# A change to a kernel

A Trainium2 kernel in Tile for eight cores. Each change is traced through the code before it is run; then its result is given, and at the end why.

## The inputs

From the reference program:

~~~python
D_MODEL = 1024
BATCH = 1
SEQ = 256
DEPTH = 2
GRID_W = 64
CTX_LEN = 256
HEAD_DIM = 64
RET_HEADS = 4
RET_DK = 64
RET_DV = 128
RET_CHUNK = 128
NA_HEADS = 8
NA_ROWS = 8
NA_COLS = 16
GQA_Q_HEADS = 8
GQA_KV_HEADS = 2
GQA_GROUP = GQA_Q_HEADS // GQA_KV_HEADS
Q_BLOCK = 128
D_FF = 4 * D_MODEL
ROPE_BASE = 10000.0
NORM_EPS = 1e-6
NEG_INF = -1e30
RET_QK_W = RET_HEADS * RET_DK
RET_V_W = RET_HEADS * RET_DV
NA_W = NA_HEADS * HEAD_DIM
GQA_Q_W = GQA_Q_HEADS * HEAD_DIM
GQA_KV_W = GQA_KV_HEADS * HEAD_DIM
SPLIT_SIZES = (RET_QK_W, RET_QK_W, RET_V_W, RET_V_W, NA_W, NA_W, NA_W,
               GQA_Q_W, GQA_KV_W, GQA_KV_W, D_MODEL, D_MODEL, D_MODEL)
SPLIT_POINTS = tuple(int(v) for v in np.cumsum(SPLIT_SIZES)[:-1])
IN_W = int(sum(SPLIT_SIZES))
kernel_name = "hybrid_retention_natten_gqa_dit_block"
_drawn_inputs = setup_float32
def setup_float32(seed: int = 0) -> dict:
    key = jax.random.key(0)
    ks = jax.random.split(key, 24)
    f32 = jnp.float32
    d = D_MODEL
    def nrm(k, shape, scale):
        return jax.random.normal(k, shape, f32) * scale
    decay_base = jnp.log(2.0 ** (5.0 + jnp.arange(RET_HEADS, dtype=f32)) - 1.0)
    return {
        "x": nrm(ks[0], (BATCH, SEQ, d), 1.0),
        "c": nrm(ks[1], (BATCH, d), 1.0),
        "ctx": nrm(ks[2], (BATCH, CTX_LEN, d), 1.0),
        "c_ctx": nrm(ks[3], (d,), 1.0),
        "w_mod": nrm(ks[4], (DEPTH, d, 6 * d), 0.5 * d ** -0.5),
        "b_mod": nrm(ks[5], (DEPTH, 6 * d), 0.02),
        "g_pre_mix": 1.0 + nrm(ks[6], (DEPTH, d), 0.1),
        "g_post_mix": 1.0 + nrm(ks[7], (DEPTH, d), 0.1),
        "g_pre_mlp": 1.0 + nrm(ks[8], (DEPTH, d), 0.1),
        "g_post_mlp": 1.0 + nrm(ks[9], (DEPTH, d), 0.1),
        "w_in": nrm(ks[10], (DEPTH, d, IN_W), d ** -0.5),
        "ret_decay_logit": decay_base + nrm(ks[11], (DEPTH, 2, RET_HEADS), 0.1),
        "na_rel_bias": nrm(ks[12], (DEPTH, NA_HEADS, 2 * NA_ROWS - 1, 2 * NA_COLS - 1), 0.1),
        "gqa_q_norm": 1.0 + nrm(ks[13], (DEPTH, HEAD_DIM), 0.1),
        "gqa_k_norm": 1.0 + nrm(ks[14], (DEPTH, HEAD_DIM), 0.1),
        "w_br_ret": nrm(ks[15], (DEPTH, RET_V_W, d), RET_V_W ** -0.5),
        "w_br_na": nrm(ks[16], (DEPTH, NA_W, d), NA_W ** -0.5),
        "w_br_gqa": nrm(ks[17], (DEPTH, GQA_Q_W, d), GQA_Q_W ** -0.5),
        "w_out": nrm(ks[18], (DEPTH, d, d), d ** -0.5),
        "w_mlp_in": nrm(ks[19], (DEPTH, d, D_FF), d ** -0.5),
        "w_mlp_out": nrm(ks[20], (DEPTH, D_FF, d), D_FF ** -0.5),
    }
def setup_float32(seed=0):
    import zlib
    import numpy as np
    out = dict(_drawn_inputs(seed))
    spreads = {}
    factors = {'na_rel_bias': 8.0, 'gqa_q_norm': 8.0, 'gqa_k_norm': 8.0}
    for name, (base, spread) in spreads.items():
        noise = np.random.default_rng([zlib.crc32(name.encode()), seed]).standard_normal(out[name].shape)
        drawn = base * np.exp(spread * noise) if base else spread * noise
        out[name] = __import__('jax').numpy.asarray(drawn.astype(out[name].dtype))
    for name, factor in factors.items():
        out[name] = (out[name] * factor).astype(out[name].dtype)
    return out
def setup_inputs():
    return {k: jnp.asarray(v).astype(jnp.bfloat16) for k, v in setup_float32(0).items()}
~~~

## The kernel

This version passes the check below.

~~~python
import numpy as np
import ml_dtypes
import concourse.bass as bass
from concourse import mybir
BF = mybir.dt.bfloat16
F32 = mybir.dt.float32
FH = mybir.dt.float16
A = mybir.AluOpType
AF = mybir.ActivationFunctionType
AX = mybir.AxisListType
G8 = [list(range(8))]
ALL = ("core_a", "core_b", "hbm")
EPS = 1e-6
def input_shard_spec():
    return {
        "na_rel_bias": (None, ALL, None, None),
        "ret_decay_logit": (None, None, ("core_a", "core_b")),
        "w_br_ret": (None, None, ALL),
        "w_br_na": (None, None, ALL),
        "w_br_gqa": (None, None, ALL),
        "w_mlp_in": (None, None, ALL),
        "w_mlp_out": (None, ALL, None),
    }
def _consts():
    c = {}
    t = np.arange(256)
    inv = 10000.0 ** (-np.arange(16, dtype=np.float64) / 16)
    pos = np.stack([t // 64, t % 64], -1).astype(np.float64)
    ang = pos[:, :, None] * inv
    cos, sin = np.cos(ang), np.sin(ang)
    cf = np.stack([cos, cos], 2).reshape(256, 64)
    sf = np.stack([sin, -sin], 2).reshape(256, 64)
    def tab(a):
        return a.reshape(2, 128, 64).transpose(1, 0, 2).reshape(128, -1)
    c["rope"] = np.concatenate([tab(cf), tab(sf)], 1).astype(np.float32)
    p = np.arange(128)
    i = np.arange(256)
    ex = []
    for f in (lambda i, j: np.maximum(i - j, 0), lambda i, j: np.maximum(j - i, 0),
              lambda i, j: 256 + i - j, lambda i, j: 256 - i + j):
        m = np.stack([f(i[None, :], (kt * 128 + p)[:, None]) for kt in range(2)], 1)
        ex.append(m.reshape(128, 512))
    c["dexp"] = np.concatenate(ex, 1).astype(np.float16)
    qc = 63 - (p % 64)
    cs = np.clip(qc - 8, 0, 48)
    kc = np.arange(64)
    inw = (kc[None] >= cs[:, None]) & (kc[None] < cs[:, None] + 16)
    c["mask"] = np.where(np.broadcast_to(inw[:, None], (128, 4, 64)), 0.0, -1e30).reshape(128, 256).astype(ml_dtypes.bfloat16)
    ident = np.eye(128)
    flip = np.zeros((128, 128))
    for b in range(2):
        for q in range(64):
            flip[b * 64 + 63 - q, b * 64 + q] = 1
    c["idf"] = np.concatenate([ident, flip, np.ones((128, 128))], 1).astype(ml_dtypes.bfloat16)
    c["idh"] = np.eye(128).astype(np.float16)
    kind = np.zeros((8, 128, 2))
    kind[:4, :, 0] = 1
    kind[4:, :, 1] = 1
    c["kind"] = kind.astype(np.float32)
    return c
def kernel(tc, ins, outs):
    nc = tc.nc
    C = {k: nc.inline_tensor(v, name="cst_" + k) for k, v in _consts().items()}
    pid = nc.sync.partition_id()
    nc.scalar.preload_act_table_set("natural_log_exp_and_others")
    def after(dmas, inst):
        for d in (dmas if isinstance(dmas, list) else [dmas]):
            tc.add_manual_dep(d.ins, inst.ins.name, mybir.DependencyInfo(mybir.DependencyClass.Sync, mybir.DependencyReason.DATA), reason="load order")
    def order(inst, prev):
        tc.add_manual_dep(inst.ins, prev.ins.name, mybir.DependencyInfo(mybir.DependencyClass.NoSync, mybir.DependencyReason.DATA), reason="issue order")
    chain = []
    def wl(d, depth=2):
        if len(chain) >= depth:
            after(d, chain[-depth])
        chain.append(d)
        return d
    out = outs[0]
    from contextlib import ExitStack
    with ExitStack() as es:
        con = es.enter_context(tc.sbuf_pool(name="con", bufs=1))
        wp = es.enter_context(tc.sbuf_pool(name="wp", bufs=1))
        wk = es.enter_context(tc.sbuf_pool(name="wk", bufs=1))
        lp = es.enter_context(tc.sbuf_pool(name="lp", bufs=2))
        pp = es.enter_context(tc.psum_pool(name="pp", bufs=1))
        def sb(pool, shape, dt, name, tag=None, bufs=None):
            kw = {}
            if bufs:
                kw["bufs"] = bufs
            return pool.tile(shape, dt, name=name, tag=tag or name, **kw)
        def psS(name):
            return pp.tile([128, 512], F32, name=name, tag="PS", bufs=4)
        def psP(name):
            return pp.tile([128, 512], F32, name=name, tag="PS", bufs=4)
        def psT(name, dt=BF):
            return pp.tile([128, 8, 128], dt, name=name, tag="T", bufs=2)
        def psO(name):
            return pp.tile([128, 512], F32, name=name, tag="O", bufs=2)
        cc_in = sb(con, [128, 2, 8], BF, "cc_in")
        nc.sync.dma_start(out=cc_in[:, 0], in_=ins["c"][0].rearrange("(p k) -> p k", k=8))
        nc.scalar.dma_start(out=cc_in[:, 1], in_=ins["c_ctx"].rearrange("(p k) -> p k", k=8))
        idf = sb(con, [128, 3, 128], BF, "idf")
        identh_ = sb(con, [128, 128], FH, "idh")
        ident, flip, ones, identh = idf[:, 0, :], idf[:, 1, :], idf[:, 2, :], identh_[:]
        def load_wmod0(l):
            w = sb(wp, [128, 8, 768], BF, f"wmod{l}", tag="wmod")
            v = ins["w_mod"][l].rearrange("(p k) n -> p k n", k=8)
            for h in range(2):
                wl(nc.sync.dma_start(out=w[:, 4 * h:4 * h + 4, 0:256], in_=v[:, 4 * h:4 * h + 4, bass.ds(pid * 256, 256)]), 3)
            return w
        def load_wmod1(l):
            w = wmod[l]
            v = ins["w_mod"][l].rearrange("(p k) n -> p k n", k=8)
            for h in range(4):
                wl(nc.sync.dma_start(out=w[:, 2 * h:2 * h + 2, 256:768], in_=v[:, 2 * h:2 * h + 2, bass.ds(pid * 512 + 2048, 512)]), 4)
        def load_vecs(l, eng):
            vr = sb(con, [80, 128], BF, f"vr{l}")
            eng.dma_start(out=vr[0:48], in_=ins["b_mod"][l].rearrange("(k p) -> k p", p=128))
            for n, nm in enumerate(("g_pre_mix", "g_post_mix", "g_pre_mlp", "g_post_mlp")):
                eng.dma_start(out=vr[48 + 8 * n:56 + 8 * n], in_=ins[nm][l].rearrange("(k p) -> k p", p=128))
            return vr
        H64 = lambda e: bass.ds(e, 64)
        def load_win(l, dep=None):
            w = sb(wp, [128, 8, 704], BF, f"win{l}", tag="win")
            wg = sb(wp, [128, 8, 384], BF, f"wing{l}", tag="wing")
            v = ins["w_in"][l].rearrange("(k p) n -> p k n", p=128)
            o_rq, o_rk, o_rv, o_rg, o_nq, o_nk, o_nv, o_gq, o_gk, o_gv, o_g = (
                0, 256, 512, 1024, 1536, 2048, 2560, 3072, 3584, 3712, 3840)
            kv = (pid // 4) * 64
            rh = (pid // 2) * 64
            own = pid * 64
            oth = (pid // 2) * 128 + (1 - (pid % 2)) * 64
            offs = [kv + o_gk, rh + o_rk, own + o_nk, own + o_nv, kv + o_gv, own + o_rv, oth + o_rv,
                    own + o_gq, rh + o_rq, own + o_nq, own + o_rg]
            for n, e in enumerate(offs):
                d_ = wl(nc.sync.dma_start(out=w[:, :, n * 64:n * 64 + 64], in_=v[:, :, H64(e)]), 4)
                if dep is not None:
                    after(d_, dep)
            def gates(dep=None):
                for n in range(3):
                    d_ = wl(nc.sync.dma_start(out=wg[:, :, n * 128:128 + n * 128], in_=v[:, :, bass.ds(pid * 128 + (o_g + n * 1024), 128)]), 3)
                    if dep is not None:
                        after(d_, dep)
            return (w, wg), gates
        def load_wbr(l):
            w = sb(wp, [128, 3, 4, 128], BF, f"wbr{l}", tag="wbr", bufs=2)
            for n, nm in enumerate(("w_br_ret", "w_br_na", "w_br_gqa")):
                wl(nc.sync.dma_start(out=w[:, n], in_=ins[nm][l].rearrange("(p i) n -> p i n", i=4)), 4)
            return w
        def load_wout(l):
            w = sb(wp, [128, 8, 1024], BF, f"wout{l}", tag="wout")
            v = ins["w_out"][l].rearrange("(k p) n -> p k n", p=128)
            for h in range(8):
                wl(nc.sync.dma_start(out=w[:, h], in_=v[:, h]), 4)
            return w
        def load_w1(l):
            w1 = sb(wp, [128, 8, 512], BF, f"w1_{l}", tag="w1")
            v = ins["w_mlp_in"][l].rearrange("(k p) n -> p k n", p=128)
            for h in range(4):
                wl(nc.sync.dma_start(out=w1[:, 2 * h:2 * h + 2], in_=v[:, 2 * h:2 * h + 2]), 4)
            return w1
        def load_w2(l):
            w2 = sb(wp, [128, 4, 1024], BF, f"w2_{l}", tag="w2")
            v = ins["w_mlp_out"][l].rearrange("(k p) n -> p k n", p=128)
            for h in range(4):
                wl(nc.sync.dma_start(out=w2[:, h], in_=v[:, h]), 4)
            return w2
        wmod = {0: load_wmod0(0)}
        xt = []
        xin = sb(wk, [128, 4, 1024], BF, "xin", tag="part")
        for t in range(4):
            x_ = xin[:, t]
            src = ins["x"] if t < 2 else ins["ctx"]
            wl(nc.sync.dma_start(out=x_, in_=src[0, (t % 2) * 128:(t % 2) * 128 + 128, :]), 8)
            xt.append(x_)
        nc.scalar.dma_start(out=identh_[:], in_=C["idh"][:, :])
        nc.scalar.dma_start(out=idf[:].rearrange("p a b -> p (a b)"), in_=C["idf"][:, :])
        vr = {0: load_vecs(0, nc.gpsimd)}
        rope = sb(con, [128, 2, 2, 64], F32, "rope")
        bias_raw, gains, zlg = {}, {}, {}
        def load_small(l):
            br = sb(con, [128, 2, 256], BF, f"braw{l}")
            for r in range(4):
                s_ = bass.AP(ins["na_rel_bias"], l * 465 + (7 - r) * 31 - 48, [[1, 64], [31, 4], [1, 64]])
                nc.sync.dma_start(out=br[(r % 2) * 64:(r % 2) * 64 + 64, r // 2, :].rearrange("p (i k) -> p i k", i=4), in_=s_)
            bias_raw[l] = br
        def load_gz(l, eng):
            gn = sb(con, [128, 2, 64], BF, f"gain{l}")
            for n, nm in enumerate(("gqa_k_norm", "gqa_q_norm")):
                eng.dma_start(out=gn[:, n], in_=bass.AP(ins[nm], l * 64, [[0, 128], [1, 64]]))
            gains[l] = gn
            z = sb(con, [128, 2], BF, f"z{l}")
            eng.dma_start(out=z[:], in_=bass.AP(ins["ret_decay_logit"], l * 2, [[0, 128], [1, 2]]))
            zlg[l] = z
        epsc = sb(con, [128, 1], F32, "epsc")
        nc.vector.memset(epsc[:], EPS)
        ln8 = sb(con, [128, 1], F32, "ln8")
        nc.vector.memset(ln8[:], float(np.log(0.125)))
        onec = sb(con, [128, 1], F32, "onec")
        nc.vector.memset(onec[:], 1.0)
        def rsqrt(dst, src, n, b=None):
            nc.scalar.activation(dst, src, AF.Ln, bias=epsc[0:dst.shape[0]], scale=1.0 / n)
            if b is None:
                nc.scalar.activation(dst, dst, AF.Exp, scale=-0.5)
            else:
                nc.scalar.activation(dst, dst, AF.Exp, scale=-0.5, bias=b)
        def sigmoid_(dst, src, tmp, eng):
            nc.scalar.activation(tmp, src, AF.Exp, scale=-1.0)
            eng.tensor_scalar(tmp, tmp, 1e18, 1.0, op0=A.min, op1=A.add)
            nc.scalar.activation(tmp, tmp, AF.Ln)
            nc.scalar.activation(dst, tmp, AF.Exp, scale=-1.0)
        ccf = cc_in[:].rearrange("p a b -> p (a b)")
        sg = sb(con, [128, 16], F32, "sg")
        sgt = sb(con, [128, 16], F32, "sgt")
        silT = sb(con, [128, 2, 8], BF, "silT")
        sigmoid_(sg[:], ccf, sgt[:], nc.vector)
        nc.vector.tensor_tensor(out=silT[:].rearrange("p a b -> p (a b)"), in0=sg[:], in1=ccf, op=A.mult)
        def ag(dst, src, pat, n=16, form="repeat", stream=None):
            with tc.collective(replica_groups=G8, shared_outs=[dst], sems=1) as cc:
                cc.remote_dma_broadcast_einops(dst, src, remote_sem=cc.sems[0], **{form: pat})
                cc.wait_inc(cc.sems[0], 16, acquire=[dst])
        mod = {}
        vTs = {}
        def mod_compute(l, parts, prev=None, defer=False):
            blocks = list(range(0 if 0 in parts else 2, 6 if 1 in parts else 2))
            nb = len(blocks)
            mp = psO(f"modps{l}{parts[0]}")
            for n, j in enumerate(blocks):
                for k in range(8):
                    o_ = nc.tensor.matmul(mp[:, 2 * n:2 * n + 2], wmod[l][:, k, j * 128:j * 128 + 128], silT[:, :, k], start=(k == 0), stop=(k == 7))
                    if prev is not None and n == 0 and k == 0:
                        order(o_, prev)
            mo = sb(con, [128, 2 * nb], F32, f"mo{l}{parts[0]}")
            cp = nc.vector.tensor_copy(mo[:], mp[:, 0:2 * nb])
            mg = sb(con, [128, 8, 2 * nb], F32, f"mg{l}{parts[0]}")
            if defer:
                return lambda: mod_finish(l, parts, mo, mg)
            mod_finish(l, parts, mo, mg)
            return cp
        def mod_finish(l, parts, mo, mg):
            ag(mg[:], mo[:], "R p c -> S p R c")
            if 0 in parts:
                vp = psT(f"vps{l}")
                nc.tensor.transpose(vp[:, 0, 0:80], vr[l][:], ident[0:80, 0:80])
                vT = sb(con, [128, 80], F32, f"vT{l}")
                nc.vector.tensor_copy(vT[:], vp[:, 0, 0:80])
                vTs[l] = vT
            vT = vTs[l]
            gv = lambda n: vT[:, 48 + 8 * n:56 + 8 * n].unsqueeze(2).broadcast_to([128, 8, 2])
            for part in parts:
                nv = 16 if part == 0 else 32
                m = sb(con, [128, nv, 2], F32, f"mod{l}{part}")
                b0 = 0 if part == 0 else 16
                c0 = 0 if part == 0 or len(parts) == 1 else 4
                nj = 2 if part == 0 else 4
                for j in range(nj):
                    nc.vector.tensor_tensor(out=m[:].rearrange("p (r j) c -> p r j c", r=8)[:, :, j, :], in0=mg[:, :, c0 + 2 * j:c0 + 2 * j + 2],
                                            in1=vT[:, b0:b0 + nv].rearrange("p (r j) -> p r j", r=8)[:, :, j:j + 1].broadcast_to([128, 8, 2]), op=A.add)
                for v, n in (((1, 0),) if part == 0 else ((4, 2),)):
                    s_ = m[:, 8 * v - b0:8 * v - b0 + 8, :]
                    nc.vector.scalar_tensor_tensor(s_, s_, 1.0, gv(n), op0=A.add, op1=A.mult)
                for v, n in (() if part == 0 else ((2, 1), (5, 3))):
                    s_ = m[:, 8 * v - b0:8 * v - b0 + 8, :]
                    nc.vector.tensor_tensor(out=s_, in0=s_, in1=gv(n), op=A.mult)
                if part == 1 or l == 1:
                    ms = sb(con, [128, nv], F32, f"ms{l}{part}")
                    nc.vector.tensor_scalar(ms[:], m[:, :, 0], kind[:, 0:1], None, op0=A.mult)
                    nc.vector.scalar_tensor_tensor(ms[:], m[:, :, 1], kind[:, 1:2], ms[:], op0=A.mult, op1=A.add)
                    mod[l, part, "own"] = ms
                mod[l, part] = m
        cp0 = mod_compute(0, (0,))
        W_, win0_gates = load_win(0)
        win = {0: W_}
        wl(nc.sync.dma_start(out=rope[:].rearrange("p a b c -> p (a b c)"), in_=C["rope"][:, :]))
        load_gz(0, nc.sync)
        load_small(0)
        mask = sb(con, [128, 256], BF, "mask")
        nc.sync.dma_start(out=mask[:], in_=C["mask"][:, :])
        dexp = sb(con, [128, 4, 512], mybir.dt.float16, "dexp")
        wl(nc.sync.dma_start(out=dexp[:].rearrange("p a b -> p (a b)"), in_=C["dexp"][:, :]))
        kind = sb(con, [128, 2], F32, "kind")
        nc.sync.dma_start(out=kind[:], in_=C["kind"][bass.ds(pid, 1)].rearrange("a p k -> p (a k)"))
        win0_gates()
        load_wmod1(0)
        xo = sb(wk, [64, 2, 1024], BF, "xo", tag="uT")
        nc.sync.dma_start(out=xo[:, 0], in_=ins["x"][0, bass.ds((pid % 4) * 64, 64), :])
        nc.sync.dma_start(out=xo[:, 1], in_=ins["ctx"][0, bass.ds((pid % 4) * 64, 64), :])
        wbr = {0: load_wbr(0)}
        wout = {0: load_wout(0)}
        w12 = {0: (load_w1(0), load_w2(0))}
        vr[1] = load_vecs(1, nc.sync)
        load_small(1)
        load_gz(1, nc.sync)
        hT0 = sb(wk, [128, 8, 512], FH, "hT0", tag="hT", bufs=2)
        xT = sb(wk, [128, 8, 512], FH, "xT", tag="rv")
        junk = sb(wk, [128, 1024], BF, "junk", tag="x1b")
        junk2 = sb(wk, [128, 1024], BF, "junk2", tag="pt")
        xs = sb(con, [128, 4], F32, "xs")
        xr = sb(con, [128, 4], F32, "xr")
        for t in range(4):
            if t % 2 == 0:
                nc.scalar.activation(junk[:], xt[t], AF.Square, accum_out=xs[:, t:t + 1])
            else:
                nc.vector.scalar_tensor_tensor(junk2[:], xt[t], 1.0, xt[t], op0=A.mult, op1=A.mult, accum_out=xs[:, t:t + 1])
            rsqrt(xr[:, t:t + 1], xs[:, t:t + 1], 1024)
            xh = sb(lp, [128, 1024], FH, f"xh{t}", tag="xh")
            nc.vector.tensor_scalar(xh[:], xt[t], xr[:, t:t + 1], None, op0=A.mult)
            tp = psT(f"xtp{t}", FH)
            for k in range(8):
                nc.tensor.transpose(tp[:, k, :], xh[:, k * 128:k * 128 + 128], identh)
            if t % 2 == 0:
                nc.vector.tensor_copy(xT[:, :, t * 128:t * 128 + 128], tp[:])
            else:
                nc.scalar.copy(xT[:, :, t * 128:t * 128 + 128], tp[:])
        for kd in range(2):
            for k in range(8):
                eng = nc.vector
                eng.tensor_scalar(hT0[:, k, kd * 256:kd * 256 + 256],
                                  xT[:, k, kd * 256:kd * 256 + 256],
                                  mod[0, 0][:, 8 + k, kd:kd + 1], mod[0, 0][:, k, kd:kd + 1], op0=A.mult, op1=A.add)
        xres = sb(wk, [128, 8, 64], F32, "xres0")
        def residual0(prev):
            xf = sb(wk, [64, 1024], BF, "xf", tag="xo2")
            o_ = nc.vector.tensor_scalar(xf[:], xo[:, 0], kind[0:64, 0:1], None, op0=A.mult)
            nc.vector.scalar_tensor_tensor(xf[:], xo[:, 1], kind[0:64, 1:2], xf[:], op0=A.mult, op1=A.add)
            tp = psT("xotp")
            for k in range(8):
                nc.tensor.transpose(tp[:, k, 0:64], xf[:, k * 128:k * 128 + 128], ident[0:64, 0:64])
            nc.vector.tensor_copy(xres[:], tp[:, :, 0:64])
            order(o_, prev)
        def post_norm(zps, n, G, xr_, nm):
            sq = sb(wk, [128, 8, n], BF, f"sq{nm}", tag="sq")
            nc.scalar.activation(sq[:], zps, AF.Square)
            t_ = sb(wk, [128, 8, n], F32, f"pt{nm}", tag="pt")
            nc.vector.tensor_tensor(out=t_[:], in0=zps, in1=G.unsqueeze(2).broadcast_to([128, 8, n]), op=A.mult)
            sp = psO(f"ssq{nm}")
            for k in range(8):
                nc.tensor.matmul(sp[:, 0:n], ones, sq[:, k, :], start=(k == 0), stop=(k == 7))
            rs = sb(wk, [128, n], F32, f"rs{nm}", tag="rs")
            rsqrt(rs[:], sp[:, 0:n], 1024)
            xn = sb(wk, [128, 8, n], F32, f"xn{nm}", tag="xn", bufs=2)
            for h in range(2):
                hs = slice(4 * h, 4 * h + 4)
                nc.vector.tensor_tensor(out=t_[:, hs], in0=t_[:, hs], in1=rs[:].unsqueeze(1).broadcast_to([128, 4, n]), op=A.mult)
                nc.vector.tensor_tensor(out=xn[:, hs], in0=t_[:, hs], in1=xr_[:, hs], op=A.add)
            return xn
        def pre_norm(xn, n, Am, Bm, nm):
            sq = sb(wk, [128, 8, n], BF, f"sq2{nm}", tag="sq")
            t_ = sb(wk, [128, 8, n], F32, f"pt2{nm}", tag="pt")
            sp = psO(f"ssq2{nm}")
            for h in range(2):
                hs = slice(4 * h, 4 * h + 4)
                nc.scalar.activation(sq[:, hs], xn[:, hs], AF.Square)
                nc.vector.tensor_tensor(out=t_[:, hs], in0=xn[:, hs], in1=Am[:, hs].unsqueeze(2).broadcast_to([128, 4, n]), op=A.mult)
                for k in range(4 * h, 4 * h + 4):
                    nc.tensor.matmul(sp[:, 0:n], ones, sq[:, k, :], start=(k == 0), stop=(k == 7))
            rs = sb(wk, [128, n], F32, f"rs2{nm}", tag="rs")
            rsqrt(rs[:], sp[:, 0:n], 1024)
            ho = sb(wk, [128, 8, n], FH, f"ho{nm}", tag="ho", bufs=2)
            for h in range(2):
                hs = slice(4 * h, 4 * h + 4)
                nc.vector.tensor_tensor(out=t_[:, hs], in0=t_[:, hs], in1=rs[:].unsqueeze(1).broadcast_to([128, 4, n]), op=A.mult)
                nc.vector.tensor_tensor(out=ho[:, hs], in0=t_[:, hs], in1=Bm[:, hs].unsqueeze(2).broadcast_to([128, 4, n]), op=A.add)
            return ho
        def ag2(dst, src, pat, halves, form="repeat"):
            with tc.collective(replica_groups=G8, shared_outs=[dst[:]], sems=halves[0]) as cc:
                for h in range(halves[0]):
                    cc.remote_dma_broadcast_einops(halves[1](dst, h), halves[2](src, h), remote_sem=cc.sems[h], **{form: pat})
                for h in range(halves[0]):
                    cc.wait_inc(cc.sems[h], 16, acquire=[halves[1](dst, h)])
        def layer(l, hT, xres):
            last = l == 1
            ntq = 2 if last else 4
            NT = ntq * 128
            W, Wg = win[l]
            if l == 0:
                hmv = lambda k, n: hT[:, k, 0:n]
            else:
                hmv = lambda k, n: hT[:, 0:n // 64, k, :]
            def proj(o, t, k, w, **kw):
                if l == 0:
                    return nc.tensor.matmul(o, hT[:, k, t * 128:t * 128 + 128], w, **kw)
                else:
                    for hf in range(2):
                        r = nc.tensor.matmul(o[hf * 64:hf * 64 + 64], hT[:, 2 * t + hf, k, :], w, **kw)
                    return r
            rt = sb(wk, [128, 2, 2, 2, 2, 64], F32, f"rt{l}", tag="rt")
            for cs in range(2):
                for a in range(2):
                    nc.gpsimd.tensor_tensor(out=rt[:, cs, :, a, 0, :], in0=rope[:, cs], in1=gains[l][:, a, :].unsqueeze(1).broadcast_to([128, 2, 64]), op=A.mult)
                    nc.gpsimd.tensor_copy(rt[:, cs, :, a, 1, :], rope[:, cs])
            b8 = sb(wk, [128, 2, 256], BF, f"b8{l}", tag="b8")
            for t in range(2):
                nc.vector.tensor_tensor(out=b8[:, t], in0=bias_raw[l][:, t], in1=mask[:], op=A.add)
            vt = sb(wk, [128, 4, 256], BF, f"vt{l}", tag="vt")
            pT = sb(wk, [128, 2, 512], FH, f"pT{l}", tag="pT")
            nT = sb(wk, [64, 2, 512], FH, f"nT{l}", tag="nT")
            rgs = sb(wk, [128, 4, 64], F32, f"rgs{l}", tag="rgs")
            first = None
            for a in range(2):
                for t in range(4 if a == 0 else ntq):
                    nw, c0 = (448, 0) if a == 0 else (256, 448)
                    pj = psP(f"pj{l}{t}{a}")
                    for k in range(8):
                        i_ = proj(pj[:, 0:nw], t, k, W[:, k, c0:c0 + nw], start=(k == 0), stop=(k == 7))
                        first = first or i_
                    st = sb(lp, [128, 1], F32, f"st{l}{t}{a}", tag="st")
                    rstd = sb(lp, [128, 1], F32, f"rst{l}{t}{a}", tag="rst")
                    jk = sb(lp, [128, 64], F32, f"jk{l}{t}{a}", tag="jk")
                    nc.scalar.activation(jk[:], pj[:, 0:64], AF.Square, accum_out=st[:])
                    rsqrt(rstd[:], st[:], 64, ln8[:] if a else None)
                    tk = sb(lp, [128, 3, 64], FH, f"tk{l}{t}{a}", tag="tk")
                    nc.scalar.activation(tk[:, 2, :], pj[:, 128:192], AF.Copy, scale=0.125 if a else 1.0)
                    if a == 0:
                        nc.scalar.copy(vt[:, t], pj[:, 192:448])
                    else:
                        nc.scalar.copy(rgs[:, t, :], pj[:, 192:256])
                    if t < 2:
                        t1 = sb(lp, [128, 2, 64], F32, f"t1{l}{t}{a}", tag="t1")
                        u = sb(lp, [128, 2, 64], F32, f"u{l}{t}{a}", tag="u")
                        w_ = sb(lp, [128, 2, 64], F32, f"w{l}{t}{a}", tag="w")
                        x4 = pj[:, 0:128].rearrange("p (g d) -> p g d", g=2)
                        nc.vector.tensor_tensor(out=t1[:], in0=x4, in1=rt[:, 0, t, a], op=A.mult)
                        nc.vector.tensor_tensor(out=u[:], in0=x4, in1=rt[:, 1, t, a], op=A.mult)
                        sv = lambda T: T[:].rearrange("p g (x s f) -> p (g x) s f", s=2, f=16)
                        for s in range(2):
                            nc.vector.tensor_tensor(out=sv(w_)[:, :, s, :], in0=sv(t1)[:, :, s, :], in1=sv(u)[:, :, 1 - s, :], op=A.add)
                        nc.vector.tensor_scalar(tk[:, 0, :], w_[:, 0, :], rstd[:], None, op0=A.mult)
                        nc.vector.tensor_copy(tk[:, 1, :], w_[:, 1, :])
                    else:
                        nc.vector.scalar_tensor_tensor(tk[:, 0, :], pj[:, 0:64], rstd[:], gains[l][:, a, :], op0=A.mult, op1=A.mult)
                        nc.vector.tensor_copy(tk[:, 1, :], pj[:, 64:128])
                    tp = psT(f"qkT{l}{t}{a}", FH)
                    nc.tensor.transpose(tp[:, 0, :], tk[:, 0:2, :].rearrange("p a b -> p (a b)"), identh)
                    nc.tensor.transpose(tp[0:64, 1, :], tk[:, 2, :], identh)
                    tok = slice(t * 128, t * 128 + 128)
                    nc.vector.tensor_copy(pT[:, a, tok], tp[:, 0, :])
                    nc.scalar.copy(nT[:, a, tok], tp[0:64, 1, :])
            zt = sb(lp, [128, 2], F32, f"zt{l}", tag="zt")
            za = sb(lp, [128, 2], F32, f"za{l}", tag="za")
            nc.vector.tensor_scalar(za[:], zlg[l][:], -1.0, None, op0=A.mult)
            nc.vector.tensor_tensor(out=za[:], in0=za[:], in1=zlg[l][:], op=A.max)
            nc.scalar.activation(zt[:], za[:], AF.Exp, scale=-1.0)
            lg = sb(lp, [128, 2], F32, f"lg{l}", tag="lg")
            nc.scalar.activation(lg[:], zt[:], AF.Ln, bias=onec[:])
            nc.vector.tensor_scalar(za[:], zlg[l][:], 0.0, None, op0=A.min)
            nc.vector.tensor_tensor(out=lg[:], in0=za[:], in1=lg[:], op=A.subtract)
            dtmp = sb(wk, [128, 512], F32, f"dtmp{l}", tag="acc")
            dtm2 = sb(wk, [128, 512], F32, f"dtm2{l}", tag="tm")
            D = sb(wk, [128, 2, 2, 256], F32, f"D{l}", tag="D")
            Df = D[:].rearrange("p a b c -> p a (b c)")
            nc.vector.tensor_scalar(dtmp[:], dexp[:, 0], lg[:, 0:1], None, op0=A.mult)
            nc.vector.scalar_tensor_tensor(dtmp[:], dexp[:, 1], lg[:, 1:2], dtmp[:], op0=A.mult, op1=A.add)
            nc.scalar.activation(Df[:, 0], dtmp[:], AF.Exp, bias=ln8[:])
            nc.scalar.activation(dtmp[:], dexp[:, 2], AF.Exp, scale=lg[:, 0:1], bias=ln8[:])
            nc.scalar.activation(dtm2[:], dexp[:, 3], AF.Exp, scale=lg[:, 1:2], bias=ln8[:])
            nc.gpsimd.tensor_tensor(out=Df[:, 1], in0=dtmp[:], in1=dtm2[:], op=A.add)
            rsg = sb(wk, [128, 4, 64], F32, f"rsg{l}", tag="rsg")
            rtmp = sb(wk, [128, 4, 64], F32, f"rtmp{l}", tag="rtmp")
            sigmoid_(rsg[:, 0:ntq], rgs[:, 0:ntq], rtmp[:, 0:ntq], nc.vector)
            nc.gpsimd.tensor_tensor(out=rsg[:, 0:ntq], in0=rsg[:, 0:ntq], in1=rgs[:, 0:ntq], op=A.mult)
            sig = sb(wk, [128, 3, 512], BF, f"sig{l}", tag="sig")
            yT0 = sb(wk, [64, 512], BF, f"yT0{l}", tag="yT0")
            yT12 = sb(wk, [128, 512], BF, f"yT12{l}", tag="yT12")
            steps = {}
            def at(n, f):
                steps.setdefault(n, []).append(f)
            class Item:
                pass
            def softmax_item(n, t, b):
                it = Item()
                nk = 512 if t < 2 else 256
                k0 = 512 - nk
                n4 = nk // 128
                qs = slice(t * 128, t * 128 + 128)
                qT, kT, vc = (nT[:, 1, qs], nT[:, 0, k0:512], 0) if b == 1 else (pT[0:64, 1, qs], pT[0:64, 0, k0:512], 64)
                def scores():
                    it.S = psS(f"S{l}{t}{b}")
                    wb = b == 1 and t < 2
                    nc.tensor.matmul(it.S[:, 0:nk], qT, kT, start=True, stop=not wb)
                    if wb:
                        nc.tensor.matmul(it.S[:, 0:256], flip, b8[:, t], start=False, stop=True)
                def expo():
                    it.mx = sb(lp, [128, 1], F32, f"mx{l}{t}{b}", tag="mx", bufs=4)
                    nc.vector.reduce_max(it.mx[:], it.S[:, 0:nk], axis=AX.X, negate=True)
                    it.P = sb(lp, [128, 512], FH, f"Pm{l}{t}{b}", tag="Pm", bufs=3)
                    it.rs = sb(lp, [128, 1], F32, f"rsum{l}{t}{b}", tag="rsum", bufs=4)
                    nc.scalar.activation(it.P[:, 0:nk], it.S[:, 0:nk], AF.Exp, bias=it.mx[:], accum_out=it.rs[:])
                def norm():
                    nc.vector.reciprocal(it.rs[:], it.rs[:])
                    nc.vector.tensor_scalar(it.P[:, 0:nk], it.P[:, 0:nk], it.rs[:], None, op0=A.mult)
                def transp():
                    it.T = psT(f"PT{l}{t}{b}", FH)
                    for kt in range(n4):
                        nc.tensor.transpose(it.T[:, kt, :], it.P[:, kt * 128:kt * 128 + 128], identh)
                def tcopy():
                    it.PT = sb(lp, [128, 4, 128], FH, f"PTs{l}{t}{b}", tag="PTs", bufs=3)
                    if b == 1:
                        nc.vector.tensor_copy(it.PT[:, 0:n4], it.T[:, 0:n4])
                    else:
                        nc.scalar.copy(it.PT[:, 0:n4], it.T[:, 0:n4])
                def pv():
                    if b == 2:
                        Ot[t] = psO(f"O{l}{t}")
                    o = Ot[t][0:64, 0:128] if b == 2 else Ot[t][64:128, 0:128]
                    for kt in range(n4):
                        nc.tensor.matmul(o, vt[:, kt + k0 // 128, vc:vc + 64], it.PT[:, kt, :], start=(kt == 0), stop=(kt == n4 - 1))
                def ocopy():
                    nc.vector.tensor_copy(yT12[:, qs], Ot[t][:, 0:128])
                at(n, scores)
                at(n + 2, transp)
                at(n + 3, pv)
                at(n, expo)
                at(n + 2, tcopy)
                if b == 1:
                    at(n + 3, ocopy)
                at(n + 1, norm)
            Ot = {}
            R = Item()
            R.W = {}
            def ret_scores(qk, kp):
                S = psS(f"RS{l}{qk}{kp}")
                for j in range(2):
                    kt = kp * 2 + j
                    nc.tensor.matmul(S[:, j * 256:j * 256 + 256], pT[64:128, 0, kt * 128:kt * 128 + 128], pT[64:128, 1, qk * 256:qk * 256 + 256], start=True, stop=True)
                if qk not in R.W:
                    R.W[qk] = sb(lp, [128, 4, 256], BF, f"Wt{l}{qk}", tag="Wt")
                dd = Df[:, 1] if (qk == 0 and kp == 1) else Df[:, 0]
                nc.vector.tensor_tensor(out=R.W[qk][:, 2 * kp:2 * kp + 2].rearrange("p a b -> p (a b)"), in0=S[:], in1=dd, op=A.mult)
            R.O, R.ro, R.yr = {}, {}, {}
            def ret_pv(qk):
                R.O[qk] = psO(f"RO{l}{qk}")
                kts = range(0 if qk == 0 else 2, 4)
                for t2 in range(2):
                    for kt in kts:
                        nc.tensor.matmul(R.O[qk][:, t2 * 128:t2 * 128 + 128], R.W[qk][:, kt, t2 * 128:t2 * 128 + 128], vt[:, kt, 128:256], start=(kt == kts[0]), stop=(kt == 3))
                so = sb(lp, [128, 2], F32, f"so{l}{qk}", tag="so")
                for t2 in range(2):
                    jk2 = sb(lp, [128, 128], F32, f"jk2{l}{qk}{t2}", tag="jk2")
                    nc.scalar.activation(jk2[:], R.O[qk][:, t2 * 128:t2 * 128 + 128], AF.Square, accum_out=so[:, t2:t2 + 1])
                R.ro[qk] = sb(lp, [128, 2], F32, f"ro{l}{qk}", tag="ro")
                rsqrt(R.ro[qk][:], so[:], 128)
            def ret_gate(qk):
                R.yr[qk] = sb(lp, [128, 2, 64], BF, f"yr{l}{qk}", tag="yr")
                for t2 in range(2):
                    nc.vector.scalar_tensor_tensor(R.yr[qk][:, t2], R.O[qk][:, t2 * 128:t2 * 128 + 64], R.ro[qk][:, t2:t2 + 1], rsg[:, qk * 2 + t2, :], op0=A.mult, op1=A.mult)
            def ret_T(qk):
                tp = psT(f"yrT{l}{qk}")
                for t2 in range(2):
                    nc.tensor.transpose(tp[0:64, t2, :], R.yr[qk][:, t2, :], ident)
                nc.scalar.copy(yT0[:, qk * 256:qk * 256 + 256], tp[0:64, 0:2, :].rearrange("p a b -> p (a b)"))
            G = {}
            def gate_mm(b, k0, k1):
                if k0 == 0:
                    G[b] = psP(f"gp{l}{b}")
                for k in range(k0, k1):
                    R.last = nc.tensor.matmul(G[b][:, 0:NT], Wg[:, k, b * 128:128 + b * 128], hmv(k, NT), start=(k == 0), stop=(k == 7))
            gts = {}
            def gate_1(b):
                gts[b] = sb(lp, [128, 512], F32, f"gt{l}{b}", tag="gt")
                nc.scalar.activation(gts[b][:, 0:NT], G[b][:, 0:NT], AF.Exp, scale=-1.0)
            def gate_2(b):
                nc.vector.tensor_scalar(gts[b][:, 0:NT], gts[b][:, 0:NT], 1e18, 1.0, op0=A.min, op1=A.add)
            def gate_3(b):
                nc.scalar.activation(gts[b][:, 0:NT], gts[b][:, 0:NT], AF.Ln)
            def gate_4(b):
                nc.scalar.activation(sig[:, b, 0:NT], gts[b][:, 0:NT], AF.Exp, scale=-1.0)
            n = 0
            for t in range(ntq):
                for b in (2, 1):
                    softmax_item(n, t, b)
                    n += 1
            at(1, lambda: ret_scores(0, 0))
            at(2, lambda: ret_scores(0, 1))
            at(4, lambda: ret_pv(0))
            at(5, lambda: ret_gate(0))
            at(6, lambda: ret_T(0))
            if l == 0:
                at(3, lambda: ret_scores(1, 1))
                at(6, lambda: ret_pv(1))
                at(7, lambda: ret_gate(1))
                at(8, lambda: ret_T(1))
                mf = []
                at(3, lambda: mf.append(mod_compute(0, (1,), defer=True)))
            nst = n + 3 if l == 0 else n + 3
            per = 24 // (9 if l == 0 else 6)
            for c in range(0, 24, 2):
                at(c // per + 1, lambda c=c: gate_mm(c // 8, c % 8, c % 8 + 2))
            for b in range(3):
                e = (b * 8 + 6) // per + 1
                at(e + 1, lambda b=b: gate_1(b))
                at(e + 2, lambda b=b: gate_2(b))
                at(e + 2, lambda b=b: gate_3(b))
                at(e + 2, lambda b=b: gate_4(b))
            rank = {"scores": 0, "transp": 1, "pv": 2, "tcopy": 4, "expo": 5, "norm": 7, "ocopy": 6}
            EN = mybir.EngineType
            with tc.manual_schedule(engines={EN.PE, EN.Activation, EN.DVE}):
                for n in sorted(steps):
                    for f in sorted(steps[n], key=lambda f: rank.get(f.__name__, 3)):
                        f()
            if l == 0:
                mf[0]()
                residual0(R.last)
            if l == 0:
                wmod[1] = load_wmod0(1)
                load_wmod1(1)
            if l == 1:
                w12[1] = (load_w1(1), load_w2(1))
            ysrc = [lambda i: yT0[i::4, 0:NT], lambda i: yT12[64 + i:128:4, 0:NT], lambda i: yT12[i:64:4, 0:NT]]
            yA = [sb(wk, [128, 4, 512], BF, f"yA{l}{b}", tag=f"yA{b}") for b in range(3)]
            with tc.collective(replica_groups=G8, shared_outs=[y_[:] for y_ in yA], sems=3) as cc:
                for b in (0, 2, 1):
                    for i in range(4):
                        cc.remote_dma_broadcast_einops(yA[b][:, i, 0:NT], ysrc[b](i), remote_sem=cc.sems[b], repeat="R p f -> S (R p) f")
                for b in (0, 2, 1):
                    cc.wait_inc(cc.sems[b], 64, acquire=[yA[b][:]])
            y2 = sb(wk, [128, 512], BF, f"y2{l}", tag="y2")
            acc = sb(wk, [128, 512], F32, f"acc{l}", tag="acc")
            tm = sb(wk, [128, 512], F32, f"tm{l}", tag="tm")
            for n, b in enumerate((0, 2, 1)):
                bp = psP(f"bp{l}{b}")
                for i in range(4):
                    i_ = nc.tensor.matmul(bp[:, 0:NT], wbr[l][:, b, i, :], yA[b][:, i, 0:NT], start=(i == 0), stop=(i == 3))
                d = acc if n == 0 else tm
                nc.vector.tensor_tensor(out=d[:, 0:NT], in0=bp[:, 0:NT], in1=sig[:, b, 0:NT], op=A.mult)
                if n:
                    o_ = y2 if n == 2 else acc
                    nc.vector.tensor_tensor(out=o_[:, 0:NT], in0=acc[:, 0:NT], in1=tm[:, 0:NT], op=A.add)
            nt = NT // 8
            yx = sb(wk, [128, 8, 64], BF, f"yx{l}", tag="yx")
            ag(yx[:, :, 0:nt], y2[:, 0:NT].rearrange("p (s t) -> p s t", t=nt), "R p S t -> S p R t", form="rearrange")
            zp = psS(f"zp{l}")
            zv = zp[:, 0:8 * nt].rearrange("p (m t) -> p m t", t=nt)
            for m in range(8):
                for k in range(8):
                    i_ = nc.tensor.matmul(zv[:, m, :], wout[l][:, k, m * 128:m * 128 + 128], yx[:, k, 0:nt], start=(k == 0), stop=(k == 7))
                    if l == 0 and m == 0 and k == 0:
                        win[1], win1_gates = load_win(1, i_)
            if l == 0:
                msv = lambda v: mod[0, 1, "own"][:, 8 * v - 16:8 * v - 8]
            else:
                msv = lambda v: mod[1, 1][:, 8 * v - 16:8 * v - 8, 0]
            xn = post_norm(zv, nt, msv(2), xres, f"a{l}")
            ho = pre_norm(xn, nt, msv(4), msv(3), f"a{l}")
            h2 = sb(wk, [128, 8, 8, nt], FH, f"h2{l}", tag="hT", bufs=2)
            nh = 2 - l
            kh = 8 // nh
            ag2(h2, ho, "R p k t -> S p R k t", (nh, lambda x, h: x[:, :, kh * h:kh * h + kh, :], lambda x, h: x[:, kh * h:kh * h + kh, :]))
            w1, w2 = w12[l]
            uT = sb(wk, [128, 4, 512], BF, f"uT{l}", tag="uT")
            ups = [psP(f"up{l}{m}") for m in range(4)]
            for hh in range(nh):
                for m in range(4):
                    for k in range(kh * hh, kh * hh + kh):
                        i_ = nc.tensor.matmul(ups[m][:, 0:NT], w1[:, k, m * 128:m * 128 + 128], h2[:, :, k, :], start=(k == 0), stop=(k == 7))
            if l == 0:
                win1_gates(i_)
                wbr[1] = load_wbr(1)
                wout[1] = load_wout(1)
            for m in range(4):
                up = ups[m]
                ru = sb(lp, [128, 512], BF, f"ru{l}{m}", tag="ru")
                nc.scalar.activation(ru[:, 0:NT], up[:, 0:NT], AF.Relu)
                nc.vector.tensor_tensor(out=uT[:, m, 0:NT], in0=ru[:, 0:NT], in1=ru[:, 0:NT], op=A.mult)
            if l == 0:
                mod_compute(1, (0, 1))
            part = sb(wk, [128, 8, 8, nt], BF, f"part{l}", tag="part")
            for m in range(8):
                mp = psP(f"mp{l}{m}")
                for k in range(4):
                    nc.tensor.matmul(mp[:, 0:NT], w2[:, k, m * 128:m * 128 + 128], uT[:, k, 0:NT], start=(k == 0), stop=(k == 3))
                src = mp[:, 0:NT].rearrange("p (s t) -> p s t", t=nt)
                if m % 2:
                    nc.vector.tensor_copy(part[:, :, m, :], src)
                else:
                    nc.scalar.copy(part[:, :, m, :], src)
            rv = sb(wk, [128, 8, 8, nt], BF, f"rv{l}", tag="rv")
            ag2(rv, part, "R p S m t -> S p R m t", (nh, lambda x, h: x[:, :, kh * h:kh * h + kh, :], lambda x, h: x[:, :, kh * h:kh * h + kh, :]), form="rearrange")
            zp2 = psS(f"zq{l}")
            for hh in range(nh):
                for r in range(8):
                    nc.tensor.matmul(zp2[:, hh * kh * nt:(hh * kh + kh) * nt], ident, rv[:, r, hh * kh:hh * kh + kh].rearrange("p m t -> p (m t)"), start=(r == 0), stop=(r == 7))
            zv2 = zp2[:, 0:8 * nt].rearrange("p (m t) -> p m t", t=nt)
            return post_norm(zv2, nt, msv(5), xn, f"b{l}")
        x1 = layer(0, hT0, xres)
        m1l = mod[1, 0, "own"]
        h1 = pre_norm(x1, 64, m1l[:, 8:16], m1l[:, 0:8], "h1")
        hT1 = sb(wk, [128, 8, 8, 64], FH, "hT1", tag="hT", bufs=2)
        ag2(hT1, h1, "R p k t -> S p R k t", (2, lambda x, h: x[:, :, 4 * h:4 * h + 4, :], lambda x, h: x[:, 4 * h:4 * h + 4, :]))
        x1b = sb(wk, [128, 8, 64], BF, "x1b")
        nc.gpsimd.tensor_copy(x1b[:], x1[:])
        x1g = sb(wk, [128, 8, 8, 64], BF, "x1g", tag="rv")
        ag(x1g[:], x1b[:], "R p k t -> S p R k t")
        xr1 = sb(wk, [128, 8, 32], BF, "xr1")
        nc.sync.dma_start(out=xr1[:], in_=x1g[:, bass.ds(pid // 2, 1), :, bass.ds((pid % 2) * 32, 32)].rearrange("p a k t -> p (a k) t"))
        x2 = layer(1, hT1, xr1)
        x2b = sb(wk, [128, 8, 32], BF, "x2b")
        nc.vector.tensor_copy(x2b[:], x2[:])
        tp = psT("otp")
        for k in range(8):
            nc.tensor.transpose(tp[0:32, k, :], x2b[:, k, :], ident)
        xo2 = sb(wk, [32, 1024], BF, "xo2")
        nc.vector.tensor_copy(xo2[:], tp[0:32].rearrange("p k f -> p (k f)"))
        og = sb(wk, [128, 2, 1024], BF, "og", tag="uT")
        with tc.collective(replica_groups=G8, shared_outs=[og[:]], sems=1) as cc:
            for i in range(2):
                cc.remote_dma_broadcast_einops(og[:, i, :], xo2[i::2, :], remote_sem=cc.sems[0], repeat="R p f -> S (R p) f")
            cc.wait_inc(cc.sems[0], 32, acquire=[og[:]])
        nc.sync.dma_start(out=out[0].rearrange("(p i) f -> p i f", i=2), in_=og[:])
~~~

## The check

Each version is built for the chip and then run in the instruction-level simulator with its race detector on. The run must end, and the outputs must be finite and agree with the reference within bounds. A version can fail by a data race, a semaphore race, a deadlock, NaN or inf, wrong values, a read of memory that it has not written, or a refusal by the build. The simulator fills memory that was never written with NaN and refuses most reads of bytes that still belong to an earlier tile. Tile gives a tile its slot at its first write; tiles of one tag take their slots in the order in which the code first writes them, while other ready work may be reordered; a deadlock over slots is found when the kernel is built.

## Change 1, to the kernel above

~~~diff
--- before.py
+++ after.py
@@ -479,9 +479,10 @@
                     nc.tensor.matmul(it.S[:, 0:nk], qT, kT, start=True, stop=not wb)
                     if wb:
                         nc.tensor.matmul(it.S[:, 0:256], flip, b8[:, t], start=False, stop=True)
-                def expo():
+                def maxi():
                     it.mx = sb(lp, [128, 1], F32, f"mx{l}{t}{b}", tag="mx", bufs=4)
                     nc.vector.reduce_max(it.mx[:], it.S[:, 0:nk], axis=AX.X, negate=True)
+                def expo():
                     it.P = sb(lp, [128, 512], FH, f"Pm{l}{t}{b}", tag="Pm", bufs=3)
                     it.rs = sb(lp, [128, 1], F32, f"rsum{l}{t}{b}", tag="rsum", bufs=4)
                     nc.scalar.activation(it.P[:, 0:nk], it.S[:, 0:nk], AF.Exp, bias=it.mx[:], accum_out=it.rs[:])
@@ -507,21 +508,24 @@
                 def ocopy():
                     nc.vector.tensor_copy(yT12[:, qs], Ot[t][:, 0:128])
                 at(n, scores)
-                at(n + 2, transp)
-                at(n + 3, pv)
-                at(n, expo)
-                at(n + 2, tcopy)
+                at(n + 1, maxi)
+                at(n + 1, expo)
+                at(n + 2, norm)
+                at(n + 3, transp)
+                at(n + 3, tcopy)
+                at(n + 4, pv)
                 if b == 1:
-                    at(n + 3, ocopy)
-                at(n + 1, norm)
+                    at(n + 4, ocopy)
             Ot = {}
             R = Item()
             R.W = {}
             def ret_scores(qk, kp):
-                S = psS(f"RS{l}{qk}{kp}")
+                S = R.S = psS(f"RS{l}{qk}{kp}")
                 for j in range(2):
                     kt = kp * 2 + j
                     nc.tensor.matmul(S[:, j * 256:j * 256 + 256], pT[64:128, 0, kt * 128:kt * 128 + 128], pT[64:128, 1, qk * 256:qk * 256 + 256], start=True, stop=True)
+            def ret_mult(qk, kp):
+                S = R.S
                 if qk not in R.W:
                     R.W[qk] = sb(lp, [128, 4, 256], BF, f"Wt{l}{qk}", tag="Wt")
                 dd = Df[:, 1] if (qk == 0 and kp == 1) else Df[:, 0]
@@ -533,6 +537,7 @@
                 for t2 in range(2):
                     for kt in kts:
                         nc.tensor.matmul(R.O[qk][:, t2 * 128:t2 * 128 + 128], R.W[qk][:, kt, t2 * 128:t2 * 128 + 128], vt[:, kt, 128:256], start=(kt == kts[0]), stop=(kt == 3))
+            def ret_sq(qk):
                 so = sb(lp, [128, 2], F32, f"so{l}{qk}", tag="so")
                 for t2 in range(2):
                     jk2 = sb(lp, [128, 128], F32, f"jk2{l}{qk}{t2}", tag="jk2")
@@ -569,33 +574,40 @@
                 for b in (2, 1):
                     softmax_item(n, t, b)
                     n += 1
-            at(1, lambda: ret_scores(0, 0))
-            at(2, lambda: ret_scores(0, 1))
-            at(4, lambda: ret_pv(0))
-            at(5, lambda: ret_gate(0))
-            at(6, lambda: ret_T(0))
+            def rk(f, r):
+                f.rank = r
+                return f
+            def ret_seq(n0, qk):
+                n = n0
+                for kp in range(0 if qk == 0 else 1, 2):
+                    at(n, rk(lambda kp=kp: ret_scores(qk, kp), 2))
+                    at(n + 1, rk(lambda kp=kp: ret_mult(qk, kp), 2.5))
+                    n += 1
+                at(n + 1, rk(lambda: ret_pv(qk), 5))
+                at(n + 2, rk(lambda: ret_sq(qk), 1.5))
+                at(n + 3, rk(lambda: ret_gate(qk), 5))
+                at(n + 4, rk(lambda: ret_T(qk), 6))
+            ret_seq(1, 0)
             if l == 0:
-                at(3, lambda: ret_scores(1, 1))
-                at(6, lambda: ret_pv(1))
-                at(7, lambda: ret_gate(1))
-                at(8, lambda: ret_T(1))
+                ret_seq(3, 1)
                 mf = []
-                at(3, lambda: mf.append(mod_compute(0, (1,), defer=True)))
-            nst = n + 3 if l == 0 else n + 3
-            per = 24 // (9 if l == 0 else 6)
-            for c in range(0, 24, 2):
-                at(c // per + 1, lambda c=c: gate_mm(c // 8, c % 8, c % 8 + 2))
+                at(4, rk(lambda: mf.append(mod_compute(0, (1,), defer=True)), 7))
+            per = 3
+            for c in range(0, 24, per):
+                for c1 in range(c, c + per):
+                    at(c // per + 1, rk(lambda c=c1: gate_mm(c // 8, c % 8, c % 8 + 1), 3))
             for b in range(3):
-                e = (b * 8 + 6) // per + 1
-                at(e + 1, lambda b=b: gate_1(b))
-                at(e + 2, lambda b=b: gate_2(b))
-                at(e + 2, lambda b=b: gate_3(b))
-                at(e + 2, lambda b=b: gate_4(b))
-            rank = {"scores": 0, "transp": 1, "pv": 2, "tcopy": 4, "expo": 5, "norm": 7, "ocopy": 6}
+                e = (b * 8 + 7) // per + 1
+                at(e + 1, rk(lambda b=b: gate_1(b), 8))
+                at(e + 1, rk(lambda b=b: gate_2(b), 9))
+                at(e + 2, rk(lambda b=b: gate_3(b), 8))
+                at(e + 2, rk(lambda b=b: gate_4(b), 9))
+            ranks = {"transp": 0, "scores": 1, "pv": 4, "norm": 0, "maxi": 1, "tcopy": 3, "ocopy": 4, "expo": 3.5}
+            rank = lambda f: f.rank if hasattr(f, "rank") else ranks[f.__name__]
             EN = mybir.EngineType
             with tc.manual_schedule(engines={EN.PE, EN.Activation, EN.DVE}):
                 for n in sorted(steps):
-                    for f in sorted(steps[n], key=lambda f: rank.get(f.__name__, 3)):
+                    for f in sorted(steps[n], key=rank):
                         f()
             if l == 0:
                 mf[0]()
~~~

### Trace

1. Hunks in order.
- `expo` is split into `maxi` (`mx`, DVE) and `expo` (`Pm`, `rsum`, ACT).
- Item steps move: `maxi` and `expo` to n+1, `norm` to n+2, `transp` and `tcopy` to n+3, `pv` and `ocopy` to n+4. Tags: PS (4), O (2), T (2), Pm (3), PTs (3).
- `ret_scores` is split. The tile is kept in `R.S`, and `ret_mult` reads `R.S` one step later.
- `ret_pv` is split. `ret_sq` (ACT, `so`, `jk2`, `ro`) runs one step after it.
- `ret_seq`, `rk` and new ranks replace the fixed step numbers. `mod_compute` moves to step 4, rank 7. `gate_mm` goes three k per step.

2. Steps for l = 0. `ret_seq(1, 0)` has kp = 0 and 1: scores at 1 and 2, mult at 2 and 3, after which n = 3. So `ret_pv(0)` is at 4 (rank 5), `ret_sq(0)` at 5 (1.5), `ret_gate(0)` at 6 (5) and `ret_T(0)` at 7 (6). `ret_seq(3, 1)` has kp = 1 only: scores at 3, mult at 4, pv at 5, sq at 6, gate at 7, T at 8. The step argument of `at` is evaluated at the call, and `kp=kp` binds the pair, so late binding of `n` does no harm.

3. Does `ret_mult` read the tile that its own pair wrote? At step 2, `ret_scores(0, 1)` has rank 2 and runs `S = R.S = psS(...)`. `ret_mult(0, 0)` has rank 2.5 and then runs `S = R.S`, which is now RS01. At step 3 `ret_scores(1, 1)` again replaces `R.S` before `ret_mult(0, 1)`, which reads RS11. `ret_mult(1, 1)` at step 4 reads RS11, correctly. For l = 1, `ret_mult(0, 0)` and `ret_mult(0, 1)` both read RS01. So the retention weights of the x queries come from the wrong keys. The bytes read are written and finite. This is a wrong-value fault, if the kernel gets as far as running.

4. PS tag, four slots. Step 1 first-writes S1, RS00 and G0 beside S0, four tiles. RS00 has no reader because of step 3, so it ends with its matmuls. Step 2 adds S2 and RS01 beside S1 and G0: four. At step 3 come S3 and RS11 beside S2 and G0: four. Then `gate_mm` at rank 3 covers c1 = 6, 7, 8, and c1 = 8 opens G1 as a fifth tile. Does that block for ever?

5. G1 needs one of the four. S2 ends with `expo` of item 2 on ACT (step 3, rank 3.5). In front of it on ACT stands `tcopy` of item 0, which needs `transp` of item 0 at rank 0, ahead of G1 on PE. `maxi` of item 2 is rank 1 on DVE and needs only S2. Nothing in front of that `expo` needs G1, so the slot comes free on another engine. Step 4's `scores` of item 4 likewise gets a slot from S3, through `maxi` and `expo` of item 3, or from RS11, through `ret_mult(1, 1)`. PS closes at these points without a cycle.

6. Small tags. `Pm` has 3: P0 is last read by `transp` at step 3, rank 0, and P3 is first written at step 4. `PTs` has 3: it is written at n+3 and read at n+4. `mx` is written and read within step n+1. T has 2: an item's T is written at rank 0 and copied at rank 3 of the same step, and `ret_T` copies its own tile at once. These close.

7. O tag, two slots, step 4 by rank.
- Rank 4: `pv` of item 0 (b = 2) runs `Ot[t] = psO(...)`, so O0 takes a slot.
- Rank 5: `ret_pv(0)` runs `R.O[qk] = psO(...)`, so RO0 takes the other.
- Rank 7: `mod_compute(0, (1,), defer=True)` runs `mp = psO(...)`, a third tile, first written by a matmul on PE.

Which of the two can be released before that matmul?

8. O0. Its last accesses are `pv` of item 1, which writes `Ot[t][64:128, 0:128]`, and then `ocopy`. Item 1 has n = 1, so both are at step 5. That `pv` is a PE matmul after the mod matmuls in the order laid out inside `tc.manual_schedule(engines={EN.PE, EN.Activation, EN.DVE})`. PE cannot reach it while the mod matmul waits. O0 stays held.

9. RO0. Its readers are `ret_sq(0)` (ACT, step 5) and `ret_gate(0)` (DVE, step 6), which reads `R.O[qk][:, t2 * 128:t2 * 128 + 64]`. The ACT read may well be reached: `tcopy` and `expo` of earlier steps depend on earlier PE work. The DVE read is the question. `mod_compute` itself issues `cp = nc.vector.tensor_copy(mo[:], mp[:, 0:2 * nb])`, a DVE instruction at step 4, rank 7. It stands before every DVE instruction of steps 5 and 6, and it needs the mod matmuls. So DVE waits at `cp`, `cp` waits on PE, PE waits for a slot, and the slot waits on `ret_gate(0)` behind `cp`. The cycle is closed. `defer=True` puts off only `mod_finish`; the matmuls and `cp` remain in place.

10. Could a slot of another kind serve? `psO` passes `tag="O", bufs=2`, and the earlier tile `modps00` was copied out long before. Before the change, the mod call stood at step 3, beside O0 alone, and `cp` freed its slot ahead of `ret_pv(0)` at step 4. That room is gone, because `pv` of item 0 and `ret_pv(0)` now share step 4 in front of it. The cycle depends on the listed engines keeping the written order, which is the stated use of the block. The body of `manual_schedule` is not printed.

11. Remaining places. G0 is read by `gate_1(0)` at step 4, rank 8, ACT. All its matmuls end at step 3, since (7)//3 + 1 = 3. G1 ends at k = 7, c = 15, step 6, and `gate_1(1)` is at 7. `gate_1` to `gate_4` keep their order. Bank pairs stay apart, as each PSUM tile fills one bank. The Trainium skill's PSUM page demands guarding by bank and quadrant: between live tiles the separate banks satisfy that, and inside one tile Tile serialises same-bank pairs of two engines. No operand is new for its engine.

12. Two faults. The stale `R.S` would give finite wrong retention values, but only in a run. The O-tag cycle at step 4 of layer 0 (O0, RO0, then the mod tile, with `cp` in front of `ret_gate(0)` on DVE) leaves no slot under the written engine orders, and it would be found at the build, before any value is computed. The forecast is a deadlock, with wrong values next should the order be relaxed.

Verdict before the run: it deadlocks (chance of passing: 2 in 100).

### Result

The version deadlocked.

~~~text
concourse.bass_interp.DeadlockException: Deadlock detected!
Tile modps01_711 (needed by I-712, InstMatmult from kernel.py::229) is waiting for a slot of tag 'O' of pool 'pp' (bufs=2); all of that tag's slots are held by O00_697, RO00_702.
Tile wmod1_936 (needed by I-937, InstDMACopy from kernel.py::108) is waiting for a slot of tag 'wmod' of pool 'wp' (bufs=1); all of that tag's slots are held by wmod0_117.
If the tiles on a line above must be live at the same time, raise bufs= for their tag or give some of them another tag.
Core 0, ins I-713, InstMatmult from kernel.py::229 deadlocked waiting for instruction I-712, InstMatmult from kernel.py::229 to start in instruction I-713
Core 0, ins I-714, InstMatmult from kernel.py::229 deadlocked waiting for instruction I-713, InstMatmult from kernel.py::229 to start in instruction I-714
Core 0, ins I-721, InstMatmult from kernel.py::229 deadlocked waiting for instruction I-719, InstMatmult from kernels/tile_own_b
~~~

## Trying a fix

Steps 7 to 9 found it: modps01_711, needed by I-712, waits for tag 'O' (bufs=2), held by O00_697 and RO00_702. The mod matmuls and `cp` must precede `pv` of item 0. Step 3's stale `R.S` also needs a tile kept per pair.

~~~diff
--- before.py
+++ after.py
@@ -520,11 +520,12 @@
             R = Item()
             R.W = {}
+            R.S = {}
             def ret_scores(qk, kp):
-                S = R.S = psS(f"RS{l}{qk}{kp}")
+                S = R.S[qk, kp] = psS(f"RS{l}{qk}{kp}")
                 for j in range(2):
                     kt = kp * 2 + j
                     nc.tensor.matmul(S[:, j * 256:j * 256 + 256], pT[64:128, 0, kt * 128:kt * 128 + 128], pT[64:128, 1, qk * 256:qk * 256 + 256], start=True, stop=True)
             def ret_mult(qk, kp):
-                S = R.S
+                S = R.S[qk, kp]
                 if qk not in R.W:
                     R.W[qk] = sb(lp, [128, 4, 256], BF, f"Wt{l}{qk}", tag="Wt")
@@ -592,5 +593,5 @@
                 ret_seq(3, 1)
                 mf = []
-                at(4, rk(lambda: mf.append(mod_compute(0, (1,), defer=True)), 7))
+                at(4, rk(lambda: mf.append(mod_compute(0, (1,), defer=True)), 3.7))
             per = 3
             for c in range(0, 24, per):
~~~

At rank 3.7 both O slots are free; `cp` releases the mod tile before RO0 needs it. RO1 follows `ocopy` of O0, and O1 follows `ret_gate(0)`. The keyed tiles keep RS00 and RS01 until their own multiplies. At step 3 RS11 and G1 need two PS slots, which `ret_mult(0, 1)` and `expo` of item 2 release without waiting for either. Later PS, T and `Pm` counts also close. The unprinted scheduler body leaves some risk. Chance of passing: 90 in 100.

The patched version passed the check.

The pass confirms that the O slots close with the mod call at rank 3.7; the keyed `R.S` was not run alone, nor was the patched version run on a chip. The patch cures the cycle and gives up the mod call's place at rank 7. "must precede `pv` of item 0" is false: a rank between 4 and 5 would also free the slot before `ret_pv(0)`, and step 7, rank 7, would also close, by count. Nor does the stale `R.S` need a tile kept per pair: `ret_mult` at a rank below 2 would read `R.S` before `ret_scores` of the same step replaces it.

## Why change 1 failed

A tile that waits for a slot needs every last access of some holder to be reachable under the written engine orders. The message shows the full tag, and `tc.manual_schedule` lists PE and DVE. The waiting `wmod` load likely follows, since mod matmuls still to run read the old tile.

On a chip. The build stops while the instructions are being ordered, so no program exists and nothing reaches a chip.

The trace in hindsight. The forecast of a deadlock was right. Steps 7 to 9 decided it, and the message names the same two holders, settling the doubt in step 10 over the unprinted `manual_schedule` body.

Step 3 is partly false: "the retention weights of the x queries come from the wrong keys". That fits RS01 read in place of RS00. In layer 0, `ret_mult(0, 1)` reads RS11, which has the right keys (kp=1) and the wrong queries (qk=1).

The stale `R.S` fault was never reached, so no run shows its values. The patched version does not have it: `R.S[qk, kp]` pairs each product with its own tile.

To carry over. When a hand-ordered schedule is shifted, recount each tag at each new first write, and check that some holder's last reader and writer can still run while that first write waits, including copies inside a call marked as deferred.
